# A change to a kernel

A Trainium2 kernel in Tile for eight cores. Each change is traced through the code before it is run; then its result is given, and at the end why.

## The reference

~~~python
import jax, jax.numpy as jnp
from jax import lax
import numpy as np
D_MODEL = 1024
BATCH = 1
SEQ = 2048
DEPTH = 1
HEAD_DIM = 64
N_HEADS = D_MODEL // HEAD_DIM
N_HEADS_A = N_HEADS // 2
N_KV_A = N_HEADS_A // 4
N_HEADS_B = N_HEADS - N_HEADS_A
N_KV_B = N_HEADS_B // 4
D_FF = 4 * D_MODEL
GRID_W = 64
BLOCK = 128
WINDOW = 128
N_BUCKETS = 32
MAX_DISTANCE = 128
ROPE_THETA = 10000.0
EPS = 1e-6
NEG_INF = -1e30
IN_WIDTHS = (N_HEADS_A * HEAD_DIM, N_KV_A * HEAD_DIM, N_KV_A * HEAD_DIM,
             N_HEADS_B * HEAD_DIM, N_KV_B * HEAD_DIM, N_KV_B * HEAD_DIM)
IN_TOTAL = sum(IN_WIDTHS)
kernel_name = "hybrid_axial_global_window_sink_encoder"
def rmsnorm(x, g):
    xf = x.astype(jnp.float32)
    y = xf * lax.rsqrt(jnp.mean(xf * xf, axis=-1, keepdims=True) + EPS)
    return (y * g.astype(jnp.float32)).astype(x.dtype)
def _rope_half(x, ang):
    cos = jnp.cos(ang).astype(x.dtype)
    sin = jnp.sin(ang).astype(x.dtype)
    x1, x2 = jnp.split(x, 2, axis=-1)
    return jnp.concatenate([x1 * cos - x2 * sin, x2 * cos + x1 * sin], axis=-1)
def axial_rope(x, row, col):
    half = HEAD_DIM // 2
    nf = half // 2
    freqs = ROPE_THETA ** (-jnp.arange(nf, dtype=jnp.float32) / nf)
    ang_r = row.astype(jnp.float32)[:, None] * freqs[None, :]
    ang_c = col.astype(jnp.float32)[:, None] * freqs[None, :]
    return jnp.concatenate([_rope_half(x[..., :half], ang_r),
                            _rope_half(x[..., half:], ang_c)], axis=-1)
def t5_bucket(rel):
    nb = N_BUCKETS // 2
    ret = (rel > 0).astype(jnp.int32) * nb
    n = jnp.abs(rel)
    max_exact = nb // 2
    nf = jnp.maximum(n, 1).astype(jnp.float32)
    large = max_exact + (jnp.log(nf / max_exact) / np.float32(np.log(MAX_DISTANCE / max_exact))
                         * (nb - max_exact)).astype(jnp.int32)
    large = jnp.minimum(large, nb - 1)
    return ret + jnp.where(n < max_exact, n, large)
def global_axial_gqa(q, k, v, gq, gk):
    bsz, s_len = q.shape[0], q.shape[1]
    rows = s_len // GRID_W
    row = jnp.repeat(jnp.arange(rows, dtype=jnp.int32), GRID_W)
    col = jnp.tile(jnp.arange(GRID_W, dtype=jnp.int32), rows)
    q = rmsnorm(q, gq).transpose(0, 2, 1, 3)
    k = rmsnorm(k, gk).transpose(0, 2, 1, 3)
    v = v.transpose(0, 2, 1, 3)
    q = axial_rope(q, row, col)
    k = axial_rope(k, row, col)
    grp = N_HEADS_A // N_KV_A
    nblk = s_len // BLOCK
    qb = jnp.moveaxis(q.reshape(bsz, N_KV_A, grp, nblk, BLOCK, HEAD_DIM), 3, 0)
    scale = HEAD_DIM ** -0.5
    def one_block(qblk):
        s = jnp.einsum('bkgqd,bksd->bkgqs', qblk, k).astype(jnp.float32) * scale
        p = jax.nn.softmax(s, axis=-1).astype(v.dtype)
        return jnp.einsum('bkgqs,bksd->bkgqd', p, v)
    o = lax.map(one_block, qb)
    return o.transpose(1, 0, 4, 2, 3, 5).reshape(bsz, s_len, N_HEADS_A * HEAD_DIM)
def window_sink_gqa(q, k, v, sink, rel_table):
    bsz, s_len = q.shape[0], q.shape[1]
    grp = N_HEADS_B // N_KV_B
    nblk = s_len // BLOCK
    span = 3 * BLOCK
    qb = jnp.moveaxis(q.transpose(0, 2, 1, 3).reshape(bsz, N_KV_B, grp, nblk, BLOCK, HEAD_DIM), 3, 0)
    pad = ((0, 0), (0, 0), (BLOCK, BLOCK), (0, 0))
    kp = jnp.pad(k.transpose(0, 2, 1, 3), pad)
    vp = jnp.pad(v.transpose(0, 2, 1, 3), pad)
    a = jnp.arange(BLOCK, dtype=jnp.int32)
    c = jnp.arange(span, dtype=jnp.int32)
    rel = c[None, :] - BLOCK - a[:, None]
    band = jnp.abs(rel) <= WINDOW
    bias = rel_table[t5_bucket(rel)]
    bias = bias.transpose(2, 0, 1).reshape(N_KV_B, grp, BLOCK, span).astype(jnp.float32)
    sink_l = sink.reshape(N_KV_B, grp, 1).astype(jnp.float32)
    scale = HEAD_DIM ** -0.5
    def one_block(args):
        qblk, n = args
        start = n * BLOCK
        kblk = lax.dynamic_slice_in_dim(kp, start, span, axis=2)
        vblk = lax.dynamic_slice_in_dim(vp, start, span, axis=2)
        kpos = start - BLOCK + c
        valid = band & ((kpos >= 0) & (kpos < s_len))[None, :]
        s = jnp.einsum('bkgqd,bksd->bkgqs', qblk, kblk).astype(jnp.float32) * scale + bias
        s = jnp.where(valid, s, NEG_INF)
        m = jnp.maximum(jnp.max(s, axis=-1), sink_l)
        p = jnp.exp(s - m[..., None])
        denom = jnp.sum(p, axis=-1) + jnp.exp(sink_l - m)
        w = (p / denom[..., None]).astype(vblk.dtype)
        return jnp.einsum('bkgqs,bksd->bkgqd', w, vblk)
    o = lax.map(one_block, (qb, jnp.arange(nblk, dtype=jnp.int32)))
    return o.transpose(1, 0, 4, 2, 3, 5).reshape(bsz, s_len, N_HEADS_B * HEAD_DIM)
def setup_float32(seed: int = 0) -> dict:
    key = jax.random.key(0)
    ks = jax.random.split(key, 16)
    f32 = jnp.float32
    def gain(k, shape):
        return 1.0 + 0.02 * jax.random.normal(k, shape, f32)
    return {
        "x": jax.random.normal(ks[0], (BATCH, SEQ, D_MODEL), f32),
        "w_in": jax.random.normal(ks[1], (DEPTH, D_MODEL, IN_TOTAL), f32) * D_MODEL ** -0.5,
        "w_o": jax.random.normal(ks[2], (DEPTH, D_MODEL, D_MODEL), f32) * D_MODEL ** -0.5,
        "g_pre_mix": gain(ks[3], (DEPTH, D_MODEL)),
        "g_post_mix": gain(ks[4], (DEPTH, D_MODEL)),
        "q_norm_a": gain(ks[5], (DEPTH, HEAD_DIM)),
        "k_norm_a": gain(ks[6], (DEPTH, HEAD_DIM)),
        "sink_b": 0.5 * jax.random.normal(ks[7], (DEPTH, N_HEADS_B), f32),
        "rel_bias": 0.5 * jax.random.normal(ks[8], (N_BUCKETS, N_HEADS_B), f32),
        "g_pre_ffn": gain(ks[9], (DEPTH, D_MODEL)),
        "w_ffn_up": jax.random.normal(ks[10], (DEPTH, D_MODEL, D_FF), f32) * D_MODEL ** -0.5,
        "w_ffn_down": jax.random.normal(ks[11], (DEPTH, D_FF, D_MODEL), f32) * D_FF ** -0.5,
        "g_post_ffn": gain(ks[12], (DEPTH, D_MODEL)),
    }
def reference_float32(x, w_in, w_o, g_pre_mix, g_post_mix, q_norm_a, k_norm_a, sink_b, rel_bias,
              g_pre_ffn, w_ffn_up, w_ffn_down, g_post_ffn):
    bsz, s_len, _ = x.shape
    split_idx = [int(i) for i in np.cumsum(IN_WIDTHS)[:-1]]
    for l in range(DEPTH):
        h = rmsnorm(x, g_pre_mix[l])
        proj = h @ w_in[l]
        qa, ka, va, qb, kb, vb = jnp.split(proj, split_idx, axis=-1)
        qa = qa.reshape(bsz, s_len, N_HEADS_A, HEAD_DIM)
        ka = ka.reshape(bsz, s_len, N_KV_A, HEAD_DIM)
        va = va.reshape(bsz, s_len, N_KV_A, HEAD_DIM)
        qb = qb.reshape(bsz, s_len, N_HEADS_B, HEAD_DIM)
        kb = kb.reshape(bsz, s_len, N_KV_B, HEAD_DIM)
        vb = vb.reshape(bsz, s_len, N_KV_B, HEAD_DIM)
        out_a = global_axial_gqa(qa, ka, va, q_norm_a[l], k_norm_a[l])
        out_b = window_sink_gqa(qb, kb, vb, sink_b[l], rel_bias)
        mix = jnp.concatenate([out_a, out_b], axis=-1) @ w_o[l]
        x = x + rmsnorm(mix, g_post_mix[l])
        h = rmsnorm(x, g_pre_ffn[l])
        u = jax.nn.relu(h @ w_ffn_up[l])
        f = (u * u) @ w_ffn_down[l]
        x = x + rmsnorm(f, g_post_ffn[l])
    return x
_drawn_inputs = setup_float32
def setup_float32(seed=0):
    import zlib
    import numpy as np
    out = dict(_drawn_inputs(seed))
    spreads = {}
    factors = {'g_post_mix': 10.369,
     'q_norm_a': 8.0,
     'k_norm_a': 8.0,
     'sink_b': 64.0,
     'g_pre_ffn': 37.899,
     'g_post_ffn': 59.894}
    for name, (base, spread) in spreads.items():
        noise = np.random.default_rng([zlib.crc32(name.encode()), seed]).standard_normal(out[name].shape)
        drawn = base * np.exp(spread * noise) if base else spread * noise
        out[name] = __import__('jax').numpy.asarray(drawn.astype(out[name].dtype))
    for name, factor in factors.items():
        out[name] = (out[name] * factor).astype(out[name].dtype)
    return out
def setup_inputs():
    return {k: jnp.asarray(v).astype(jnp.bfloat16) for k, v in setup_float32(0).items()}
def reference(**inputs):
    out = reference_float32(**{k: v.astype(jnp.float32) for k, v in inputs.items()})
    return jax.tree.map(lambda v: v.astype(jnp.bfloat16), out)
~~~

## The kernel

This version passes the check below.

~~~python
import numpy as np
import ml_dtypes
import concourse.bass as bass
import concourse.tile as tile
from concourse import mybir
from concourse.libnrt import PhysicalAddress
from concourse.replica_groups import get_dma_mask_from_physical, logical_to_physical_core_id
F32 = mybir.dt.float32
BF = mybir.dt.bfloat16
FH = mybir.dt.float16
AF = mybir.ActivationFunctionType
OP = mybir.AluOpType
AX = mybir.AxisListType
GROUPS = [list(range(8))]
EPS = 1e-6
NEG = -1e30
KSC = 256.0
TWO_KSC = float(np.array([KSC, KSC], np.float16).view(np.float32)[0])
WD_FREE = 2
def input_shard_spec():
    return {"x": (None, ("core_a", "core_b", "hbm"), None)}
def _rope_tables():
    freqs = 10000.0 ** (-np.arange(16, dtype=np.float64) / 16)
    s = np.arange(2048)
    ar = (s // 64)[:, None] * freqs[None, :]
    ac = (s % 64)[:, None] * freqs[None, :]
    c = np.concatenate([np.cos(ar), np.cos(ar), np.cos(ac), np.cos(ac)], 1)
    sn = np.concatenate([-np.sin(ar), np.sin(ar), -np.sin(ac), np.sin(ac)], 1)
    return np.stack([c, sn], 1).astype(np.float32)
def _bucket_onehot():
    e = np.zeros((33, 512), np.float32)
    i = np.arange(512)
    rel = i - 255
    n = np.abs(rel)
    nf = np.maximum(n, 1).astype(np.float32)
    large = 8 + (np.log(nf / np.float32(8)) / np.float32(np.log(16.0)) * 8).astype(np.int32)
    large = np.minimum(large, 15)
    b = (rel > 0) * 16 + np.where(n < 8, n, large)
    inb = n <= 128
    e[b[inb], i[inb]] = 1.0
    e[32, ~inb] = NEG
    return np.ascontiguousarray(e[:, ::-1]).astype(ml_dtypes.bfloat16)
def _edge_masks():
    m = np.zeros((8, 128, 2), np.float32)
    m[0, :, 0] = NEG
    m[7, :, 1] = NEG
    return m
KB = 1024
def kernel(tc, ins, outs):
    nc = tc.nc
    V, A, G, T, SY = nc.vector, nc.scalar, nc.gpsimd, nc.tensor, nc.sync
    out = outs[0]
    rope_d = nc.inline_tensor(_rope_tables(), name="rope_tab")
    oneh_d = nc.inline_tensor(_bucket_onehot(), name="bucket_oh")
    edge_d = nc.inline_tensor(_edge_masks(), name="edge_mask")
    vt_d = nc.dram_tensor("vt_scratch", [8, 512], BF)
    pid = nc.gpsimd.partition_id()
    with tc.sbuf_pool(name="pers", bufs=1) as pp, \
            tc.psum_pool(name="ps_s", bufs=1) as pss, \
            tc.psum_pool(name="ps_t", bufs=3) as pst, \
            tc.psum_pool(name="ps_v", bufs=1) as psv, \
            tc.sbuf_pool(name="work", bufs=2) as wk, \
            tc.sbuf_pool(name="map", bufs=1) as xp:
        cursor = [0]
        def xt(shape, dt, name, bufs=1, at=None):
            size = int(np.prod(shape[1:])) * (4 if dt == F32 else 2)
            size = (size + 31) // 32 * 32
            if at is None:
                at = cursor[0]
                cursor[0] += size * bufs
            return xp.tile(shape, dt, name=name, offset=at, bufs=bufs)
        turn = [0]
        def stile(slot=None):
            if slot is None:
                slot = turn[0]
                turn[0] = 1 - slot
            return pss.tile([128, 2, 512], F32, name=f"s{slot}", tag=f"s{slot}")
        def ttile(shape, dt=F32, name="t"):
            return pst.tile(shape, dt, name=name, tag="st")
        A.preload_act_table_set("natural_log_exp_and_others")
        x = pp.tile([128, 2, 1024], BF, name="x")
        idh = pp.tile([128, 128], FH, name="idh")
        idb = pp.tile([128, 128], BF, name="idb")
        flip = pp.tile([128, 128], BF, name="flip")
        idm = pp.tile([128, 128], BF, name="idm")
        gpm = pp.tile([128, 1024], BF, name="gpm")
        gff = pp.tile([128, 1024], BF, name="gff")
        gpf = pp.tile([128, 1024], BF, name="gpf")
        snk = pp.tile([128, 8], BF, name="snk")
        snkp = pp.tile([128, 4, 2], F32, name="snkp")
        nsnkp = pp.tile([128, 4, 2], F32, name="nsnkp")
        two = pp.tile([128, 1], F32, name="two")
        eps = pp.tile([128, 1], F32, name="eps")
        x1 = [pp.tile([128, 1024], F32, name=f"x1_{t}") for t in range(2)]
        u2 = [pp.tile([128, 32, 128], BF, name=f"u2_{t}") for t in range(2)]
        h2T = [pp.tile([128, 8, 128], BF, name=f"h2T_{t}") for t in range(2)]
        evA = xt([128, 8, 772], FH, "evA")
        QA0 = [xt([128, 4, 128], FH, f"QA0_{t}") for t in range(2)]
        QA1 = [xt([128, 4, 128], FH, f"QA1_{t}") for t in range(2)]
        Qb = [xt([128, 4, 128], BF, f"Qb_{t}") for t in range(2)]
        Mx = [xt([128, 4, 128], BF, f"Mx_{t}") for t in range(2)]
        stgB = xt([128, 2, 2, 128], BF, "stgB")
        hal = [xt([128, 2, 128], BF, f"hal{i}") for i in range(2)]
        BT = xt([128, 8, 5, 128], BF, "BT")
        att = [xt([128, 1024], BF, f"att_{t}") for t in range(2)]
        wo = xt([128, 8, 1024], BF, "wo")
        pbase = cursor[0]
        cursor[0] += 5 * KB + 3 * KB + 3 * KB
        ATT_END = cursor[0]
        def ptile(name="p"):
            return xp.tile([128, 512], BF, name=name, offset=pbase, bufs=5, tag="p")
        def petile(name="pe"):
            return xp.tile([128, 2, 384], BF, name=name, offset=pbase + 5 * KB, bufs=2, tag="pe")
        def pTtile(name="pT"):
            return xp.tile([128, 2, 3, 128], BF, name=name, offset=pbase + 8 * KB, bufs=2, tag="pT")
        win = xt([128, 8, 1536], BF, "win")
        xT = [xt([128, 8, 128], FH, f"xT{t}") for t in range(2)]
        g8 = xt([8, 128], BF, "g8")
        g8T = xt([128, 8], F32, "g8T")
        dg = [xt([128, 128], FH, f"dg{t}") for t in range(2)]
        stgV = xt([128, 260], FH, "stgV")
        stgK = xt([128, 256], FH, "stgK")
        rope = xt([128, 2, 2, 64], F32, "rope")
        gq = xt([128, 64], BF, "gq")
        gk = xt([128, 64], BF, "gk")
        gqs = xt([128, 64], BF, "gqs")
        gks = xt([128, 64], BF, "gks")
        edge = xt([128, 2], F32, "edge")
        oneh = xt([33, 512], BF, "oneh")
        taug = xt([33, 8], BF, "taug")
        taup = xt([33, 8], BF, "taup")
        vts = xt([8, 512], BF, "vts")
        warm = xt([128, 512], BF, "warm")
        junk = xt([128, 2, 1024], BF, "junk")
        CQ = xt([128, 2, 64], F32, "CQ")
        SQ = xt([128, 2, 8, 64], F32, "SQ")
        CK = xt([128, 2, 64], F32, "CK")
        SK = xt([128, 2, 2, 64], F32, "SK")
        kr = xt([128, 2, 128], FH, "kr")
        kvb = xt([128, 2, 256], BF, "kvb")
        qbr = xt([128, 2, 4, 2, 64], BF, "qbr")
        qr = xt([128, 2, 4, 2, 64], FH, "qr")
        q1 = xt([128, 512], F32, "q1")
        sqf = xt([128, 2, 512], F32, "sqf")
        raf = xt([128, 2, 512], F32, "raf")
        rbf = xt([128, 2, 512], F32, "rbf")
        sqk = xt([128, 2, 128], F32, "sqk")
        rak = xt([128, 2, 128], F32, "rak")
        rbk = xt([128, 2, 128], F32, "rbk")
        ss = xt([128, 2], F32, "ss")
        rx = xt([128, 2], F32, "rx")
        EARLY_END = cursor[0]
        EN = mybir.EngineType
        order = tc.manual_schedule(engines={EN.PE, EN.Pool, EN.DVE, EN.Activation, EN.SP})
        order.__enter__()
        xin = ins["x"][0].rearrange("(t p) d -> p t d", p=128)
        wv = ins["w_in"][0].rearrange("(k p) f -> p k f", p=128)
        SY.dma_start(out=x[:, 0, :], in_=xin[:, 0, :])
        SY.dma_start(out=g8[:], in_=ins["g_pre_mix"][0].rearrange("(k p) -> k p", p=128))
        SY.dma_start(out=x[:, 1, :], in_=xin[:, 1, :])
        SY.dma_start(out=taug[0:32, :], in_=ins["rel_bias"][:, :])
        SY.dma_start(out=oneh[:], in_=oneh_d[:, :])
        for k in (0, 4):
            SY.dma_start(out=win[:, k:k + 4, 0:256], in_=wv[:, k:k + 4, 512:768])
        SY.dma_start(out=gk[:], in_=ins["k_norm_a"][0].partition_broadcast(128))
        SY.dma_start(out=gq[:], in_=ins["q_norm_a"][0].partition_broadcast(128))
        SY.dma_start(out=win[:, :, 512:1024], in_=wv[:, :, 0:512])
        SY.dma_start(out=win[:, :, 256:512], in_=wv[:, :, 1280:1536])
        def make_ident(dst, base, step, fill=1.0):
            G.memset(dst[:], 0.0)
            G.affine_select(out=dst[:], in_=dst[:], compare_op=OP.not_equal, fill=fill,
                            base=base, pattern=[[step, 128]], channel_multiplier=1)
        make_ident(idh, 0, -1)
        make_ident(idb, 0, -1)
        V.memset(warm[:], 0.0)
        V.memset(eps[:], EPS)
        V.memset(taug[32:33, :], 1.0)
        V.memset(two[:].bitcast(FH), KSC)
        A.copy(evA[64:128, :, 0:256].bitcast(F32), two[64:128].unsqueeze(2).to_broadcast([64, 8, 128]))
        V.memset(evA[0:64, :, 256:512].bitcast(F32), TWO_KSC)
        V.memset(stgV[:].bitcast(BF), 1.0)
        G.dma_start(out=rope[:], in_=rope_d[bass.ds(pid * 256, 256), :, :].rearrange("(t p) a d -> p t a d", p=128))
        G.dma_start(out=edge[:], in_=edge_d[bass.ds(pid, 1), :, :].rearrange("o p a -> (o p) a"))
        G.dma_start(out=snk[:], in_=ins["sink_b"][0].partition_broadcast(128))
        make_ident(flip, -127, 1)
        def clear(t):
            G.memset(QA0[t][64:128], 0.0)
            G.memset(QA1[t][0:64], 0.0)
            G.memset(Mx[t][:], 0.0)
        def warm_up(n):
            wps = ttile([128, 512], name="wps")
            for i in range(n):
                T.matmul(wps[:], lhsT=warm[:, 0:128], rhs=warm[:], start=True, stop=True)
        def rstd(dst, ssq, n):
            A.activation(dst, ssq, AF.Ln, bias=eps[:], scale=1.0 / n)
            A.activation(dst, dst, AF.Exp, scale=-0.5)
        exch = tc.collective(replica_groups=GROUPS, shared_outs=[hal[0][:], hal[1][:], evA[:]], sems=3)
        cc = exch.__enter__()
        G.tensor_copy(taup[:].rearrange("k (g s) -> k g s", s=2), taug[:].rearrange("k (s g) -> k g s", s=2))
        warm_up(8)
        A.activation(junk[:, 0], x[:, 0, :], AF.Square, accum_out=ss[:, 0:1])
        V.scalar_tensor_tensor(out=junk[:, 1], in0=x[:, 1, :], scalar=1.0, in1=x[:, 1, :], op0=OP.mult, op1=OP.mult,
                               accum_out=ss[:, 1:2])
        pg = ttile([128, 8], BF, name="pg")
        T.transpose(pg[:], g8[:], idb[0:8, 0:8])
        warm_up(3)
        for t in range(2):
            rstd(rx[:, t:t + 1], ss[:, t:t + 1], 1024)
            V.tensor_scalar(dg[t][:], idh[:], rx[:, t:t + 1], None, OP.mult)
        V.tensor_copy(g8T[:], pg[:])
        def bias_rows():
            pvt = ttile([8, 512])
            T.matmul(pvt[:], lhsT=taup[:], rhs=oneh[:], start=True, stop=True)
            A.copy(vts[:], pvt[:])
            SY.dma_start(out=vt_d[:, :], in_=vts[:])
            SY.dma_start(out=win[:, 0:4, 1024:1536], in_=wv[:, 0:4, 768:1280])
        def load_bias(E, h):
            return (E.dma_start(out=BT[:, h:h + 4, 1:3, :],
                                in_=bass.AP(vt_d, h * 512 + 1, [[1, 128], [512, 4], [1, 256]])),
                    E.dma_start(out=BT[:, h:h + 4, 4, :],
                                in_=bass.AP(vt_d, h * 512 + 257, [[1, 128], [512, 4], [1, 128]])))
        for t in range(2):
            for hf in range(2):
                pt = ttile([128, 4, 128])
                for k in range(4):
                    kk = hf * 4 + k
                    T.matmul(pt[:, k, :], lhsT=x[:, t, kk * 128:(kk + 1) * 128], rhs=dg[t][:], start=True, stop=True)
                V.tensor_tensor(xT[t][:, hf * 4:hf * 4 + 4, :], pt[:],
                                g8T[:, hf * 4:hf * 4 + 4].unsqueeze(2).to_broadcast([128, 4, 128]), OP.mult)
            if t == 0:
                bias_rows()
        def proj(ps, c0, w):
            for t, k in [(t, k) for t in range(2) for k in range(8)]:
                T.matmul(ps[:, t, 0:w], lhsT=xT[t][:, k, :], rhs=win[:, k, c0:c0 + w], start=k == 0, stop=k == 7)
        def proj1(ps, t, c0, ks):
            for k in ks:
                T.matmul(ps, lhsT=xT[t][:, k, :], rhs=win[:, k, c0:c0 + 512], start=k == 0, stop=k == 7)
        def swap_g(dst, g):
            for b in range(2):
                G.tensor_copy(dst[:].rearrange("p (a b c) -> p a b c", b=2, c=16)[:, :, b, :],
                              g[:].rearrange("p (a b c) -> p a b c", b=2, c=16)[:, :, 1 - b, :])
        swap_g(gks, gk)
        G.tensor_tensor(CK[:], rope[:, :, 0, :], gk[:].unsqueeze(1).to_broadcast([128, 2, 64]), OP.mult)
        for h in range(2):
            G.tensor_tensor(SK[:, :, h, :], rope[:, :, 1, :], gks[:].unsqueeze(1).to_broadcast([128, 2, 64]), OP.mult)
        swap_g(gqs, gq)
        G.tensor_scalar_mul(gq[:], gq[:], 0.125)
        G.tensor_scalar_mul(gqs[:], gqs[:], 0.125)
        G.tensor_tensor(CQ[:], rope[:, :, 0, :], gq[:].unsqueeze(1).to_broadcast([128, 2, 64]), OP.mult)
        def sin_q(t):
            G.tensor_tensor(SQ[:, t], rope[:, t, 1, :].unsqueeze(1).to_broadcast([128, 8, 64]),
                            gqs[:].unsqueeze(1).to_broadcast([128, 8, 64]), OP.mult)
        sin_q(0)
        pka = ttile([128, 2, 128])
        proj(pka, 0, 128)
        A.activation(sqk[:], pka[:], AF.Square)
        warm_up(2)
        psq0 = psv.tile([128, 512], F32, name="psq0", tag="pv")
        proj1(psq0[:], 0, 512, range(8))
        ms = wk.tile([128, 4], F32, name="msk")
        V.tensor_reduce(ms[:], sqk[:].rearrange("p t (h d) -> p (t h) d", d=64), AX.X, OP.add)
        rsk = wk.tile([128, 4], F32, name="rsk")
        rstd(rsk[:], ms[:], 64)
        V.tensor_tensor(rak[:].rearrange("p t (h d) -> p t h d", d=64), pka[:].rearrange("p t (h d) -> p t h d", d=64),
                        CK[:].unsqueeze(2).to_broadcast([128, 2, 2, 64]), OP.mult)
        for b in range(2):
            V.tensor_tensor(rbk[:].rearrange("p t (g b c) -> p t g b c", b=2, c=16)[:, :, :, b, :],
                            pka[:].rearrange("p t (g b c) -> p t g b c", b=2, c=16)[:, :, :, 1 - b, :],
                            SK[:].rearrange("p t h (a b c) -> p t (h a) b c", b=2, c=16)[:, :, :, b, :], OP.mult)
        V.tensor_tensor(rak[:], rak[:], rbk[:], OP.add)
        V.tensor_tensor(kr[:].rearrange("p t (h d) -> p (t h) d", d=64), rak[:].rearrange("p t (h d) -> p (t h) d", d=64),
                        rsk[:].unsqueeze(2).to_broadcast([128, 4, 64]), OP.mult)
        pk = ttile([128, 2, 128], FH)
        for t in range(2):
            T.transpose(pk[:, t, :], kr[:, t, :], idh[:])
        staged = A.copy(stgK[:], pk[:].rearrange("p t c -> p (t c)"))
        A.activation(sqf[:, 0], psq0[:], AF.Square)
        iA = 0
        for s in range(2):
            lo = s * 64
            iA += cc.remote_dma_broadcast_einops(evA[lo:lo + 64, :, s * 256:(s + 1) * 256], stgK[lo:lo + 64],
                                                 remote_sem=cc.sems[1], repeat="R p f -> S p R f")
        def after(inst, dep):
            tc.add_manual_dep(inst.ins, dep.ins.name,
                              mybir.DependencyInfo(mybir.DependencyClass.Sync, mybir.DependencyReason.DATA),
                              reason="bulk load behind the gather")
        after(SY.dma_start(out=win[:, 4:8, 1024:1536], in_=wv[:, 4:8, 768:1280]), staged)
        load_bias(SY, 0)
        ps = stile()
        proj(ps, 128, 384)
        def left_edge(h):
            V.tensor_scalar(BT[:, h:h + 4, 3, :], BT[:, h:h + 4, 4, :], edge[:, 0:1], None, OP.add)
        ms = [wk.tile([128, 8], F32, name="ms") for t in range(2)]
        rs = [wk.tile([128, 8], F32, name="rs") for t in range(2)]
        def rope_q(E, t, q, between=None):
            E.tensor_tensor(raf[:, t].rearrange("p (h d) -> p h d", d=64), q.rearrange("p (h d) -> p h d", d=64),
                            CQ[:, t].unsqueeze(1).to_broadcast([128, 8, 64]), OP.mult)
            for b in range(2):
                E.tensor_tensor(rbf[:, t].rearrange("p (g b c) -> p g b c", b=2, c=16)[:, :, b, :],
                                q.rearrange("p (g b c) -> p g b c", b=2, c=16)[:, :, 1 - b, :],
                                SQ[:, t].rearrange("p h (a b c) -> p (h a) b c", b=2, c=16)[:, :, b, :], OP.mult)
            if between:
                between()
            E.tensor_tensor(raf[:, t], raf[:, t], rbf[:, t], OP.add)
        def norm_q(E, t):
            E.tensor_tensor(qr[:, t].rearrange("p g s d -> p s g d"),
                            raf[:, t].rearrange("p (s g d) -> p s g d", s=2, d=64),
                            rs[t][:].rearrange("p (s g) -> p s g", s=2).unsqueeze(3).to_broadcast([128, 2, 4, 64]),
                            OP.mult)
        def qa_place(t, gs, copy):
            pq = ttile([128, len(gs), 128], FH)
            for g in gs:
                T.transpose(pq[:, g - gs[0], :], qr[:, t, g].rearrange("p s d -> p (s d)"), idh[:])
            copy(QA0[t][0:64, gs[0]:gs[-1] + 1, :], pq[0:64])
            copy(QA1[t][64:128, gs[0]:gs[-1] + 1, :], pq[64:128])
        def qb_place(t):
            pq = ttile([128, 4, 128], BF)
            for g in range(4):
                T.transpose(pq[:, g, :], qbr[:, t, g].rearrange("p s d -> p (s d)"), idb[:])
            A.copy(Qb[t][:], pq[:])
        def qb_scale(t, ps):
            A.activation(qbr[:, t].rearrange("p g s d -> p s g d"),
                         ps.rearrange("p (s g d) -> p s g d", s=2, d=64), AF.Copy, scale=0.125)
        def mean0():
            V.tensor_reduce(ms[0][:], sqf[:, 0].rearrange("p (h d) -> p h d", d=64), AX.X, OP.add)
            rstd(rs[0][:], ms[0][:], 64)
        rope_q(V, 0, psq0[:], mean0)
        norm_q(V, 0)
        A.copy(kvb[:], ps[:, :, 128:384])
        A.copy(stgV[:].bitcast(BF).rearrange("p (t s d) -> p t s d", s=2, d=65)[:, :, :, 0:64],
               ps[:, :, 0:128].rearrange("p t (s d) -> p t s d", d=64))
        psb0, psq1 = stile()[:, 0, :], stile()[:, 0, :]
        proj1(psb0, 0, 1024, range(4))
        pk = ttile([128, 2, 2, 128])
        for t in range(2):
            T.matmul(pk[:, 1 - t, 0, :], lhsT=kvb[:, t, 0:128], rhs=flip[:], start=True, stop=True)
        for t in range(2):
            T.matmul(pk[:, 1 - t, 1, :], lhsT=flip[:], rhs=kvb[:, t, 128:256], start=True, stop=True)
        edges = A.copy(stgB[:], pk[:])
        for d in load_bias(SY, 4):
            after(d, edges)
        G.tensor_copy(snkp[:], snk[:].rearrange("p (s g) -> p g s", s=2))
        G.tensor_scalar_mul(nsnkp[:], snkp[:], -1.0)
        make_ident(idm, 0, -1, -1.0 / KSC)
        clear(0)
        clear(1)
        for arm in tc.SwitchCoreId([mybir.EngineType.Pool]):
            rank = arm.logical % 8
            phys = [logical_to_physical_core_id(arm.logical - rank + r, arm.node_id_4) for r in range(8)]
            for side, peer in ((0, (rank + 1) % 8), (1, (rank + 7) % 8)):
                pa = PhysicalAddress.from_phys(phys[peer])
                cc.remote_dma(hal[side][:], stgB[:, side], remote_sem=cc.sems[0], pid=pa.pnc, routing_id=pa.rid,
                              dma_engine_mask=get_dma_mask_from_physical(phys[rank], phys[peer]))
        for arm in tc.SwitchCoreId([mybir.EngineType.Pool]):
            rank = arm.logical % 8
            phys = [logical_to_physical_core_id(arm.logical - rank + r, arm.node_id_4) for r in range(8)]
            total = sum(bin(get_dma_mask_from_physical(phys[p], phys[rank])).count("1")
                        for p in ((rank + 1) % 8, (rank + 7) % 8))
            cc.wait_inc(cc.sems[0], total, acquire=[hal[0][:], hal[1][:]], expected_ns=3000)
        iV = cc.remote_dma_broadcast_einops(evA[:, :, 512:772], stgV[:], remote_sem=cc.sems[2], repeat="R p f -> S p R f")
        cc.wait_inc(cc.sems[1], iA, acquire=[evA[:, :, 0:512]])
        arrived = cc.wait_inc(cc.sems[2], iV, acquire=[evA[:, :, 512:772]])
        exch.__exit__(None, None, None)
        sin_q(1)
        qa_place(0, (0, 1), V.tensor_copy)
        qa_place(0, (2, 3), A.copy)
        proj1(psq1, 1, 512, range(4))
        sq8 = sqf[:, 1].rearrange("p (h d) -> p h d", d=64)
        def second_q():
            A.copy(q1[:], psq1)
            rope_q(G, 1, q1[:])
            G.tensor_tensor(sqf[:, 1], q1[:], q1[:], OP.mult)
            w = 32
            while w:
                G.tensor_tensor(sq8[:, :, 0:w], sq8[:, :, 0:w], sq8[:, :, w:2 * w], OP.add)
                w //= 2
        def norm1():
            rstd(rs[1][:], sq8[:, :, 0], 64)
            norm_q(G, 1)
        late = []
        def late_qb(n):
            if not late:
                late.append(psv.tile([128, 512], F32, name="psb1", tag="pv"))
            for k in range(len(late) - 1, len(late) - 1 + n):
                proj1(late[0][:], 1, 1024, (k,))
                late.append(k)
            if len(late) == 9:
                qb_scale(1, late[0][:])
        def kv_b(blk):
            return hal[0] if blk == 0 else hal[1] if blk == 3 else stgB[:, 2 - blk]
        after(SY.dma_start(out=wo[:], in_=ins["w_o"][0].rearrange("(k p) f -> p k f", p=128)), arrived)
        after(SY.dma_start(out=gpm[:], in_=ins["g_post_mix"][0].partition_broadcast(128)), arrived)
        after(SY.dma_start(out=gff[:], in_=ins["g_pre_ffn"][0].partition_broadcast(128)), arrived)
        evA_bf = evA[:].bitcast(BF)
        def v_of(kt, s):
            c = 512 + (kt % 2) * 130 + s * 65
            return evA_bf[:, kt // 2, c:c + 65]
        bst = {}
        def b_front(t, g, slot=None):
            if g == 0:
                bst[t] = (wk.tile([128, 8, 64], F32, name="bo", bufs=1),
                          wk.tile([128, 4, 2], F32, name="nmb"), wk.tile([128, 4, 2], F32, name="dnb"))
            pv, nm, dn = bst[t]
            sb = stile(slot)
            own, far = (slice(0, 256), slice(256, 384)) if t == 0 else (slice(128, 384), slice(0, 128))
            if t == 0:
                for s in range(2):
                    T.matmul(sb[:, s, 0:384], lhsT=idb[:], rhs=BT[:, g * 2 + s, 1:4, :],
                             start=True, stop=False, skip_group_check=True)
            for s in range(2):
                lo = s * 64
                T.matmul(sb[:, s, own], lhsT=Qb[t][lo:lo + 64, g, :], rhs=stgB[lo:lo + 64, :, 0, :],
                         start=t == 1, stop=t == 1, skip_group_check=True)
            for s in range(2):
                lo = s * 64
                T.matmul(sb[:, s, far], lhsT=Qb[t][lo:lo + 64, g, :], rhs=hal[t][lo:lo + 64, 0, :],
                         start=t == 1, stop=True, skip_group_check=True)
            mx = wk.tile([128, 2], F32, name="mxb")
            if t == 0:
                V.tensor_reduce(mx[:], sb[:, :, 0:384], AX.X, OP.max)
                V.scalar_tensor_tensor(out=nm[:, g, :], in0=mx[:], scalar=-1.0, in1=nsnkp[:, g, :],
                                       op0=OP.mult, op1=OP.min)
            else:
                sf = [sb[:, s, 0:384].rearrange("p (b c) -> p b c", b=3) for s in range(2)]
                for s in range(2):
                    V.tensor_tensor_reduce(out=sf[s], in0=sf[s], in1=BT[:, g * 2 + s, 0:5:2, :], scale=1.0,
                                           scalar=snkp[:, g, s:s + 1], op0=OP.add, op1=OP.max,
                                           accum_out=mx[:, s:s + 1])
                V.tensor_scalar(nm[:, g, :], mx[:], -1.0, None, OP.mult)
            pe = petile()
            for s in range(2):
                A.activation(pe[:, s, :], sb[:, s, 0:384], AF.Exp, bias=nm[:, g, s:s + 1],
                             accum_out=dn[:, g, s:s + 1])
            bst[t, g] = pe
            if g == 3:
                es = wk.tile([128, 4, 2], F32, name="esb")
                G.tensor_tensor(es[:], snkp[:], nm[:], OP.add)
                A.activation(es[:], es[:], AF.Exp)
                G.tensor_tensor(dn[:], dn[:], es[:], OP.add)
        def b_turn(t, g):
            pe = bst[t, g]
            pt = ttile([128, 2, 3, 128], BF)
            for s in range(2):
                for b in range(3):
                    T.transpose(pt[:, s, b, :], pe[:, s, b * 128:(b + 1) * 128], idb[:])
            pT = pTtile()
            (V.tensor_copy if t else A.copy)(pT[:], pt[:])
            bst[t, g] = pT
        def b_pv(t, g):
            bo, nm, dn = bst[t]
            pT = bst[t, g]
            pv = ttile([128, 2, 64])
            for s in range(2):
                for b in range(3):
                    T.matmul(pv[:, s, :], lhsT=pT[:, s, b, :], rhs=kv_b(t + 2 - b)[:, 1, s * 64:(s + 1) * 64],
                             start=(s == 0 and b == 0), stop=(s == 1 and b == 2), skip_group_check=True)
            (V.tensor_copy if t else A.copy)(bo[:, g * 2:g * 2 + 2, :], pv[:])
            if g < 3:
                return
            rec = wk.tile([128, 8], F32, name="recb")
            V.reciprocal(rec[:], dn[:].rearrange("p g s -> p (g s)"))
            for s in range(2):
                G.tensor_tensor(att[t][:, 512 + s * 256:768 + s * 256].rearrange("p (g d) -> p g d", d=64),
                                bo[:].rearrange("p (g s) d -> p g s d", s=2)[:, :, s, :],
                                rec[:].rearrange("p (g s) -> p g s", s=2)[:, :, s].unsqueeze(2).to_broadcast([128, 4, 64]),
                                OP.mult)
        mxs = {}
        def s_chunk(t, u, i, single=False, slot=None):
            if i == 0:
                mxs[t, u] = wk.tile([128, 2, 2, 4], F32, name="mxc")
            mxc = mxs[t, u]
            gi, c = divmod(i, 4)
            g = u * 2 + gi
            if single:
                sp = [psv.tile([128, 512], F32, name="sv", tag="pv")[:], ttile([128, 512])[:]]
            else:
                both = stile(slot)
                sp = [both[:, 1 - s, :] for s in range(2)]
            T.matmul(sp[0], lhsT=QA0[t][0:64, g, :], rhs=evA[0:64, 2 * c:2 * c + 2, 0:256],
                     start=True, stop=True)
            T.matmul(sp[1], lhsT=QA1[t][64:128, g, :], rhs=evA[64:128, 2 * c:2 * c + 2, 256:512],
                     start=True, stop=True)
            if single:
                for s in range(2):
                    V.tensor_reduce(mxc[:, gi, 1 - s, c:c + 1], sp[s], AX.X, OP.max)
            else:
                V.tensor_reduce(mxc[:, gi, :, c:c + 1], both[:], AX.X, OP.max)
            if i < 7:
                return
            gs = slice(u * 2, u * 2 + 2)
            V.tensor_reduce(Mx[t][:, gs, 0:65:64], mxc[:], AX.X, OP.max)
        def s_place(t, u):
            gs = slice(u * 2, u * 2 + 2)
            pr = ttile([128, 2, 128])
            for gi in range(2):
                T.matmul(pr[:, gi, :], lhsT=Mx[t][:, u * 2 + gi, :], rhs=idm[:], start=True, stop=True)
            A.copy(QA0[t][64:65, gs, :], pr[64:65])
            A.copy(QA1[t][0:1, gs, :], pr[0:1])
        ps_ = {}
        def st_step(t, u, kt):
            gs = slice(u * 2, u * 2 + 2)
            st = ttile([128, 512])
            r, b = kt // 2, (kt % 2) * 128
            T.matmul(st[:, 0:256], lhsT=evA[:, r, b:b + 128], rhs=QA0[t][:, gs, :],
                     start=True, stop=True)
            T.matmul(st[:, 256:512], lhsT=evA[:, r, 256 + b:384 + b], rhs=QA1[t][:, gs, :],
                     start=True, stop=True)
            p = ptile()
            A.activation(p[:], st[:], AF.Exp)
            ps_[t, u, kt] = p
        def pv_step(t, u, kt):
            if kt == 0:
                ps_[t, u] = psv.tile([128, 4, 65], F32, name="pva", tag="pv")
            pv, p = ps_[t, u], ps_[t, u, kt]
            for j in range(4):
                T.matmul(pv[:, j, :], lhsT=p[:, j * 128:(j + 1) * 128], rhs=v_of(kt, j // 2),
                         start=(kt == 0 and j == 0), stop=(kt == 15 and j == 3), skip_group_check=True)
            if kt < 15:
                return
            gs = slice(u * 2, u * 2 + 2)
            rec = wk.tile([128, 2, 2], F32, name="reca")
            V.reciprocal(rec[:], pv[:].rearrange("p (s g) d -> p s g d", s=2)[:, :, :, 64])
            V.tensor_tensor(att[t][:, 0:512].rearrange("p (s g d) -> p s g d", s=2, d=64)[:, :, gs, :],
                            pv[:].rearrange("p (s g) d -> p s g d", s=2)[:, :, :, 0:64],
                            rec[:].unsqueeze(3).to_broadcast([128, 2, 2, 64]), OP.mult)
        LAG = 3
        def soft(unit, extra):
            for kt in range(16 + LAG):
                if kt < 16:
                    st_step(*unit, kt)
                for e in extra.get(kt, ()):
                    e()
                if kt >= LAG:
                    pv_step(*unit, kt - LAG)
        def plan(*parts):
            d = {}
            for kt, fn, *args in parts:
                d.setdefault(kt, []).append(lambda fn=fn, args=args: fn(*args))
            return d
        mixs = {}
        def mix_turn(t, half):
            if t not in mixs:
                mixs[t] = wk.tile([128, 8, 128], BF, name="aT", bufs=1)
            aT = mixs[t]
            pt = ttile([128, 4, 128], BF)
            for k in range(4):
                T.transpose(pt[:, k, :], att[t][:, (half * 4 + k) * 128:(half * 4 + k + 1) * 128], idb[:])
            V.tensor_copy(aT[:, half * 4:half * 4 + 4, :], pt[:])
        def mix_mm(t, ks):
            if ks[0] == 4:
                mixs[t, 0] = stile(0 if t == 0 else 1)
            aT, ps = mixs[t], mixs[t, 0]
            for k in ks:
                for n in range(2):
                    T.matmul(ps[:, n, :], lhsT=aT[:, k, :], rhs=wo[:, k, n * 512:(n + 1) * 512],
                             start=k == 4, stop=k == 3)
        def mix_norm(t):
            psf_ = mixs[t, 0][:].rearrange("p n c -> p (n c)")
            jk = wk.tile([128, 1024], BF, name="jk", bufs=1)
            s2 = wk.tile([128, 1], F32, name="s2")
            A.activation(jk[:], psf_, AF.Square, accum_out=s2[:])
            rs = wk.tile([128, 1], F32, name="rs1")
            rstd(rs[:], s2[:], 1024)
            tmp = wk.tile([128, 1024], F32, name="tmp", bufs=1)
            V.scalar_tensor_tensor(out=tmp[:], in0=psf_, scalar=rs[:], in1=gpm[:], op0=OP.mult, op1=OP.mult)
            V.tensor_tensor(x1[t][:], tmp[:], x[:, t, :], OP.add)
        def mix_norm2(t):
            jk2 = wk.tile([128, 1024], BF, name="jk", bufs=1)
            s3 = wk.tile([128, 1], F32, name="s3")
            if t == 0:
                V.scalar_tensor_tensor(out=jk2[:], in0=x1[t][:], scalar=1.0, in1=x1[t][:], op0=OP.mult, op1=OP.mult,
                                       accum_out=s3[:])
            else:
                A.activation(jk2[:], x1[t][:], AF.Square, accum_out=s3[:])
            rs2 = wk.tile([128, 1], F32, name="rs2")
            rstd(rs2[:], s3[:], 1024)
            mixs[t, 1] = h2 = wk.tile([128, 1024], BF, name="h2", bufs=1)
            V.scalar_tensor_tensor(out=h2[:], in0=x1[t][:], scalar=rs2[:], in1=gff[:], op0=OP.mult, op1=OP.mult)
        def mix_h2T(t):
            h2 = mixs[t, 1]
            pt = ttile([128, 8, 128], BF)
            for k in range(8):
                T.transpose(pt[:, k, :], h2[:, k * 128:(k + 1) * 128], idb[:])
            V.tensor_copy(h2T[t][:], pt[:])
        ups = {}
        def up_piece(t, q, f, slot=None):
            if f == 0:
                ups[t, q] = stile(slot)
            ps = ups[t, q]
            ff = q * 8 + f
            for k in range(8):
                T.matmul(ps[:, f // 4, (f % 4) * 128:(f % 4 + 1) * 128],
                         lhsT=wup[ff // 4][:, k, (f % 4) * 128:(f % 4 + 1) * 128], rhs=h2T[t][:, k, :],
                         start=k == 0, stop=k == 7)
            if f == 7:
                r = wk.tile([128, 8, 128], BF, name="r")
                A.activation(r[:], ps[:].rearrange("p a (f c) -> p (a f) c", f=4), AF.Relu)
                V.tensor_tensor(u2[t][:, q * 8:(q + 1) * 8, :], r[:], r[:], OP.mult)
        def up_block(t, q, slot=None):
            for f in range(8):
                up_piece(t, q, f, slot)
        def ffn_down(t, between=None):
            if t == 0:
                ps = stile()
                parts = [(0, ps[:, 0, :]), (512, ps[:, 1, :])]
                order = [(n, ff) for ff in range(32) for n in range(2)]
            else:
                last = psv.tile([128, 512], F32, name="last", tag="pv")
                parts = [(0, stile()[:, 0, :]), (512, stile()[:, 0, 0:256]), (768, last[:, 0:256])]
                order = [(n, ff) for n in range(3) for ff in range(32)]
            for i, (n, ff) in enumerate(order):
                if i == 48 and between:
                    between()
                c, ps = parts[n]
                T.matmul(ps, lhsT=u2[t][:, ff, :], rhs=wdn[ff // 4][:, ff % 4, c:c + ps.shape[-1]],
                         start=ff == 0, stop=ff == 31)
            return parts
        def tail(t, parts):
            fg = [wk.tile([128, 512], F32, name=f"fg{n}", bufs=1) for n in range(2)]
            jk = wk.tile([128, 1024], BF, name="jk", bufs=1)
            s2 = [wk.tile([128, 1], F32, name=f"s2t{n}") for n in range(len(parts))]
            for n, (c, ps) in enumerate(parts):
                w = ps.shape[-1]
                A.activation(jk[:, c:c + w], ps, AF.Square, accum_out=s2[n][:])
                V.tensor_tensor(fg[c // 512][:, c % 512:c % 512 + w], ps, gpf[:, c:c + w], OP.mult)
            sm = s2[0]
            for n in range(1, len(parts)):
                nxt = wk.tile([128, 1], F32, name=f"sm{n}")
                G.tensor_tensor(nxt[:], sm[:], s2[n][:], OP.add)
                sm = nxt
            rs = wk.tile([128, 1], F32, name="rs1")
            rstd(rs[:], sm[:], 1024)
            o = [wk.tile([128, 512], BF, name=f"o{n}") for n in range(2)]
            for n in range(2):
                V.scalar_tensor_tensor(out=o[n][:], in0=fg[n][:], scalar=rs[:],
                                       in1=x1[t][:, n * 512:(n + 1) * 512], op0=OP.mult, op1=OP.add)
            return o
        wdv = ins["w_ffn_down"][0].rearrange("(f p) d -> p f d", p=128)
        s_chunk(0, 0, 0, True)
        proj1(psb0, 0, 1024, range(4, 8))
        qb_scale(0, psb0)
        left_edge(0)
        s_chunk(0, 0, 1, True)
        qb_place(0)
        s_chunk(0, 0, 2, True)
        proj1(psq1, 1, 512, range(4, 8))
        second_q()
        b_front(0, 0)
        b_front(0, 1)
        left_edge(4)
        s_chunk(0, 0, 3, True)
        b_turn(0, 0)
        b_front(0, 2)
        b_turn(0, 1)
        b_pv(0, 0)
        s_chunk(0, 0, 4, True)
        b_front(0, 3)
        s_chunk(0, 0, 5, False, 1)
        b_turn(0, 2)
        b_pv(0, 1)
        late_qb(3)
        s_chunk(0, 0, 6, False, 1)
        s_chunk(0, 0, 7, False, 0)
        late_qb(2)
        b_turn(0, 3)
        norm1()
        late_qb(3)
        turn[0] = 1
        s_chunk(0, 1, 0)
        s_place(0, 0)
        b_pv(0, 2)
        s_chunk(0, 1, 1)
        b_pv(0, 3)
        G.tensor_scalar(BT[:, :, 0, :], BT[:, :, 1, :], edge[:, 1:2], None, OP.add)
        order.__exit__(None, None, None)
        order = tc.manual_schedule(engines={EN.PE, EN.Pool})
        order.__enter__()
        soft((0, 0), plan((2, qa_place, 1, (0, 1, 2, 3), A.copy), (9, qb_place, 1), *[(2 * j - 3, s_chunk, 0, 1, j) for j in range(2, 8)],
                          (13, s_chunk, 1, 0, 0), (15, s_chunk, 1, 0, 1), (17, s_place, 0, 1)))
        wuv = ins["w_ffn_up"][0].rearrange("(k p) f -> p k f", p=128)
        wup = []
        for q in range(8):
            w = xt([128, 8, 512], BF, f"wup{q}", at=ATT_END + q * 8 * KB)
            after(SY.dma_start(out=w[:], in_=wuv[:, :, q * 512:(q + 1) * 512]), arrived)
            wup.append(w)
        after(SY.dma_start(out=gpf[:], in_=ins["g_post_ffn"][0].partition_broadcast(128)), arrived)
        soft((0, 1), plan(*[(2 * j - 3, s_chunk, 1, 0, j) for j in range(2, 8)], (12, mix_turn, 0, 1),
                          (13, s_chunk, 1, 1, 0), (15, s_chunk, 1, 1, 1), (17, s_place, 1, 0)))
        soft((1, 0), plan((0, s_chunk, 1, 1, 2, False, 0), (1, mix_turn, 0, 0),
                          *[(2 * j - 5, s_chunk, 1, 1, j, False, 1) for j in range(3, 8)],
                          (2, mix_mm, 0, (4, 5)), (4, mix_mm, 0, (6, 7)), (6, mix_mm, 0, (0, 1)),
                          (8, mix_mm, 0, (2, 3)), (9, mix_norm, 0), (13, s_place, 1, 1), (14, mix_norm2, 0)))
        soft((1, 1), plan((5, mix_h2T, 0),
                          *[(k, b_front, 1, g, 1) for g, k in enumerate((2, 6, 9, 12))],
                          *[(k, b_turn, 1, g) for g, k in enumerate((6, 9, 12, 15))],
                          *[(k, b_pv, 1, g) for g, k in enumerate((8, 11, 14, 17))],
                          *[(f + 6, up_piece, 0, 0, f, 0) for f in range(8)],
                          *[(f + 14, up_piece, 0, 1, f, 0) for f in range(5)]))
        up_piece(0, 1, 5)
        up_piece(0, 1, 6)
        mix_turn(1, 1)
        mix_turn(1, 0)
        up_piece(0, 1, 7)
        mix_mm(1, (4, 5, 6, 7, 0, 1, 2, 3))
        mix_norm(1)
        mix_norm2(1)
        turn[0] = 0
        wdn = []
        for c in range(8):
            at = ATT_END + 64 * KB + c * 8 * KB if c < WD_FREE else (c - WD_FREE) * 8 * KB
            w = xt([128, 4, 1024], BF, f"wdn{c}", at=at)
            after(SY.dma_start(out=w[:], in_=wdv[:, c * 4:(c + 1) * 4, :]), arrived)
            wdn.append(w)
        for q in (2, 3):
            up_block(0, q)
        o0 = tail(0, ffn_down(0, lambda: mix_h2T(1)))
        for q in range(4):
            up_block(1, q)
        o1 = tail(1, ffn_down(1))
        order.__exit__(None, None, None)
        SIDES = (range(1, 4), range(4, 8))
        recv = [[[xt([128, len(rs_), 512], BF, f"recv{t}{n}{i}", at=ATT_END + t * 16 * KB + n * 8 * KB + i * 3 * KB)
                  for i, rs_ in enumerate(SIDES)] for n in range(2)] for t in range(2)]
        ov = out[0].rearrange("(r t p) (n c) -> t n p r c", t=2, p=128, n=2)
        bufs = [b[:] for rt in recv for rn in rt for b in rn]
        with tc.collective(replica_groups=GROUPS, shared_outs=bufs, sems=8) as cc:
            for t, o in enumerate((o0, o1)):
                for arm in tc.SwitchCoreId([EN.Pool]):
                    rank = arm.logical % 8
                    phys = [logical_to_physical_core_id(arm.logical - rank + r, arm.node_id_4) for r in range(8)]
                    masks = [get_dma_mask_from_physical(p, phys[0]) for p in phys]
                    if rank:
                        pa = PhysicalAddress.from_phys(phys[0])
                        i = int(rank >= 4)
                        for n in range(2):
                            cc.remote_dma(recv[t][n][i][:, rank - SIDES[i][0], :], o[n][:],
                                          remote_sem=cc.sems[4 * t + 2 * n + i],
                                          pid=pa.pnc, routing_id=pa.rid, dma_engine_mask=masks[rank])
                    else:
                        if t == 0:
                            cc.wait_entry_barrier(synchronizes=bufs)
                        for n in range(2):
                            for i, rs_ in enumerate(SIDES):
                                cc.wait_inc(cc.sems[4 * t + 2 * n + i], sum(bin(masks[r]).count("1") for r in rs_),
                                            acquire=[recv[t][n][i][:]])
                for arm in tc.SwitchCoreId([EN.SP]):
                    if arm.logical % 8 == 0:
                        for n in range(2):
                            SY.dma_start(out=ov[t, n][:, 0, :], in_=o[n][:])
                        for n in range(2):
                            SY.dma_start(out=ov[t, n][:, 1:4], in_=recv[t][n][0][:])
                            SY.dma_start(out=ov[t, n][:, 4:8], in_=recv[t][n][1][:])
~~~

## The check

Each version is built for the chip and then run in the instruction-level simulator with its race detector on. The run must end, and the outputs must be finite and agree with the reference within bounds. A version can fail by a data race, a semaphore race, a deadlock, NaN or inf, wrong values, a read of memory that it has not written, or a refusal by the build. The simulator fills memory that was never written with NaN and refuses most reads of bytes that still belong to an earlier tile. Tile gives a tile its slot at its first write; tiles of one tag take their slots in the order in which the code first writes them, while other ready work may be reordered; a deadlock over slots is found when the kernel is built.

## Change 1, to the kernel above

~~~diff
--- before.py
+++ after.py
@@ -149,6 +149,8 @@
         rbk = xt([128, 2, 128], F32, "rbk")
         ss = xt([128, 2], F32, "ss")
         rx = xt([128, 2], F32, "rx")
+        QN = xt([128, 2, 128], FH, "QN")
+        half = [xt([128, 512], F32, f"half{i}") for i in range(2)]
         EARLY_END = cursor[0]
         EN = mybir.EngineType
         order = tc.manual_schedule(engines={EN.PE, EN.Pool, EN.DVE, EN.Activation, EN.SP})
@@ -273,8 +275,8 @@
         pk = ttile([128, 2, 128], FH)
         for t in range(2):
             T.transpose(pk[:, t, :], kr[:, t, :], idh[:])
+        A.activation(sqf[:, 0], psq0[:], AF.Square)
         staged = A.copy(stgK[:], pk[:].rearrange("p t c -> p (t c)"))
-        A.activation(sqf[:, 0], psq0[:], AF.Square)
         iA = 0
         for s in range(2):
             lo = s * 64
@@ -313,6 +315,7 @@
                 T.transpose(pq[:, g - gs[0], :], qr[:, t, g].rearrange("p s d -> p (s d)"), idh[:])
             copy(QA0[t][0:64, gs[0]:gs[-1] + 1, :], pq[0:64])
             copy(QA1[t][64:128, gs[0]:gs[-1] + 1, :], pq[64:128])
+            return pq
         def qb_place(t):
             pq = ttile([128, 4, 128], BF)
             for g in range(4):
@@ -362,7 +365,9 @@
         arrived = cc.wait_inc(cc.sems[2], iV, acquire=[evA[:, :, 512:772]])
         exch.__exit__(None, None, None)
         sin_q(1)
-        qa_place(0, (0, 1), V.tensor_copy)
+        pq = qa_place(0, (0, 1), V.tensor_copy)
+        A.activation(QN[0:64], pq[0:64, 0:2], AF.Copy, scale=-1.0)
+        A.activation(QN[64:128], pq[64:128, 0:2], AF.Copy, scale=-1.0)
         qa_place(0, (2, 3), A.copy)
         proj1(psq1, 1, 512, range(4))
         sq8 = sqf[:, 1].rearrange("p (h d) -> p h d", d=64)
@@ -466,7 +471,7 @@
                                 OP.mult)
         mxs = {}
         def s_chunk(t, u, i, single=False, slot=None):
-            if i == 0:
+            if (t, u) not in mxs:
                 mxs[t, u] = wk.tile([128, 2, 2, 4], F32, name="mxc")
             mxc = mxs[t, u]
             gi, c = divmod(i, 4)
@@ -487,8 +492,29 @@
                 V.tensor_reduce(mxc[:, gi, :, c:c + 1], both[:], AX.X, OP.max)
             if i < 7:
                 return
-            gs = slice(u * 2, u * 2 + 2)
-            V.tensor_reduce(Mx[t][:, gs, 0:65:64], mxc[:], AX.X, OP.max)
+            s_max(t, u)
+        def s_pair(t, u, gi, i):
+            if (t, u) not in mxs:
+                mxs[t, u] = wk.tile([128, 2, 2, 4], F32, name="mxc")
+                G.memset(mxs[t, u][:], -3.0e38)
+            mxc = mxs[t, u]
+            g = u * 2 + gi
+            tiles = []
+            for s, lo, Q in ((0, 0, QA0), (1, 64, QA1)):
+                a, b = ttile([128, 512]), psv.tile([128, 512], F32, name="sv", tag="pv")
+                K = [evA[lo:lo + 64, c * 2:c * 2 + 2, s * 256:(s + 1) * 256] for c in (2 * i, 2 * i + 1)]
+                T.matmul(a[:], lhsT=Q[t][lo:lo + 64, g, :], rhs=K[0], start=True, stop=False)
+                T.matmul(a[:], lhsT=QN[lo:lo + 64, g, :], rhs=K[1], start=False, stop=True)
+                T.matmul(b[:], lhsT=Q[t][lo:lo + 64, g, :], rhs=K[1], start=True, stop=True)
+                A.activation(half[s][:], a[:], AF.Relu)
+                tiles.append(b)
+            for s in range(2):
+                V.tensor_tensor_reduce(out=half[s][:], in0=tiles[s][:], in1=half[s][:], scale=1.0, scalar=-3.0e38,
+                                       op0=OP.add, op1=OP.max, accum_out=mxc[:, gi, s, i:i + 1])
+            if gi == 1 and i == 1:
+                s_max(t, u)
+        def s_max(t, u):
+            V.tensor_reduce(Mx[t][:, u * 2:u * 2 + 2, 0:65:64], mxs[t, u][:], AX.X, OP.max)
         def s_place(t, u):
             gs = slice(u * 2, u * 2 + 2)
             pr = ttile([128, 2, 128])
@@ -636,31 +662,27 @@
                                        in1=x1[t][:, n * 512:(n + 1) * 512], op0=OP.mult, op1=OP.add)
             return o
         wdv = ins["w_ffn_down"][0].rearrange("(f p) d -> p f d", p=128)
-        s_chunk(0, 0, 0, True)
+        s_pair(0, 0, 0, 0)
         proj1(psb0, 0, 1024, range(4, 8))
         qb_scale(0, psb0)
         left_edge(0)
-        s_chunk(0, 0, 1, True)
+        s_pair(0, 0, 0, 1)
         qb_place(0)
-        s_chunk(0, 0, 2, True)
+        s_pair(0, 0, 1, 0)
         proj1(psq1, 1, 512, range(4, 8))
         second_q()
         b_front(0, 0)
         b_front(0, 1)
         left_edge(4)
-        s_chunk(0, 0, 3, True)
+        s_pair(0, 0, 1, 1)
         b_turn(0, 0)
         b_front(0, 2)
         b_turn(0, 1)
         b_pv(0, 0)
-        s_chunk(0, 0, 4, True)
+        late_qb(3)
         b_front(0, 3)
-        s_chunk(0, 0, 5, False, 1)
         b_turn(0, 2)
         b_pv(0, 1)
-        late_qb(3)
-        s_chunk(0, 0, 6, False, 1)
-        s_chunk(0, 0, 7, False, 0)
         late_qb(2)
         b_turn(0, 3)
         norm1()
~~~

### Trace

1. Hunks in order.
   - New SBUF tiles: `QN` (FH [128,2,128]) and `half` (two F32 [128,512]).
   - The ScalarE square of `psq0` moves ahead of the `stgK` copy.
   - `qa_place` returns `pq`, and two ScalarE copies with scale -1 write `QN`.
   - `s_chunk` creates `mxc` by key test and ends in `s_max`.
   - New `s_pair` uses tags `st` (3 banks) and `pv` (1 bank), `half`, and a Pool memset of `mxc`.
   - The main sequence for unit (0,0) becomes four `s_pair` calls in place of eight `s_chunk` calls; `late_qb(3)` moves up.

2. Space. `ATT_END` sums to 64576 bytes. The early tiles ran to 133152; `QN` adds 512 and `half` 4096, giving 137760. The map already reaches `ATT_END + 80 KB` = 146496 through `wdn1`, so its maximum does not grow. The new bytes lie under `wdn0` (130112 to 138304), first written long after the last `s_pair`.

3. ScalarE reorder. Does the square of `psq0` ahead of `staged` make a cycle? `proj1(psq0[:], 0, 512, range(8))` precedes the `pk` transposes on TensorE and needs no `stgK`. The square only needs those matmuls, so ScalarE advances.

4. `QN`. `pq` has shape [128,2,128] in FH, so `pq[0:64, 0:2]` matches `QN[0:64]`, and likewise for the upper half. PSUM is a legal ScalarE source and SBUF the destination. Both halves are written before the first `s_pair`, which reads g = 0 and 1 only. Negating fp16 is exact.

5. The arithmetic of `s_pair`. For i=0, c is 0 and 1, so `evA` ranks 0:2 and 2:4; for i=1, c is 2 and 3, ranks 4:6 and 6:8. All 2048 keys are covered, 512 columns per matmul, one bank each. Tile `a` is Q·K0 with `start=True`, then plus (-Q)·K1 with `start=False`, with no other start in that bank between them. Then relu(a) + b = max(Q·K0, Q·K1), and `tensor_tensor_reduce` with add and max gives the row maximum. VectorE has one PSUM input (`tiles[s]`) and one SBUF input (`half[s]`), which the PSUM rule allows.

6. Can the single `pv` bank lock up? TensorE order is a0, a0, b0, a1, a1, b1. b1 needs b0 released; b0's last reader is the VectorE reduce for s=0, which reads b0 and `half[0]`. `half[0]` needs a0. Nothing there waits on b1, so although that reduce is written after b1's matmul, it is on another engine and runs first. Then b1 gets the bank. Row tiles 0 and 64 write separate tiles, hence separate banks at any moment; the bank's handover waits on the reduce.

7. The other `pv` users: `psq0` was read by the square and `rope_q(V, 0, ...)` before. `psb1` is first written in the moved `late_qb(3)`, after the last `s_pair` reduces have been traced. The counts 3, 2, 3 still total 8, so `len(late) == 9` triggers `qb_scale`. `pva` follows. The `st` tiles a0 and a1 are freed by the relus.

8. `s0` and `s1` turns. `psb0` is s1 and `psq1` is s0; `b_front` takes s1, s0, s1, s0 as before. The removed calls used explicit slots, so `turn` is unaffected, and `turn[0] = 1` follows anyway.

9. `mxc` contents. The Pool memset fills all 16 columns with -3.0e38; `s_pair` fills columns 0 and 1 of each (gi, s). Columns 2 and 3 stay at the neutral value, so no unwritten read occurs in `s_max`, which is called at gi=1, i=1, before `s_place(0, 0)`.

10. Is the head index of `mxc` the one that `s_max` expects? `s_chunk` single writes `mxc[:, gi, 1 - s, c:c + 1]`; the double form puts `sp[0]` (QA0) into `both[:, 1]`. So index 1 holds QA0's maximum and index 0 QA1's. `s_max` writes `Mx[t][:, ..., 0:65:64]`: index 0 to column 0, index 1 to column 64. `s_place` transposes, then copies `pr[64:65]` to `QA0[t][64:65]` and `pr[0:1]` to `QA1[t][0:1]`. QA0 therefore takes index 1.

11. `s_pair` writes `accum_out=mxc[:, gi, s, i:i + 1]`, with s=0 for QA0. Index 0 now holds QA0's maximum and index 1 QA1's. For unit (0,0), QA0 subtracts the maximum of QA1's head and the reverse: the two head groups' shifts are exchanged.

12. What does an exchanged shift do? Softmax divides by the sum through the ones column of V, so a finite shift cancels. The danger is range. `A.activation(p[:], st[:], AF.Exp)` overflows fp32 and bf16 above about 88.7, and underflows on the mirrored head.

13. Size of the scores. After the norm, q and k have rms near 8 over 64 dimensions because `q_norm_a` and `k_norm_a` are scaled by 8, so each norm is near 64 and a score is about 64·64/8 = 512 times a cosine. The cosine's spread is 1/8, so scores spread by about 64. The maximum over 2048 keys has a median near 210 and an upper tail falling by e about every 16, steeper further out.

14. Two heads' maxima for one query thus differ by some 20 to 25 typically. A gap above 88 has probability estimated near 0.002 per pair. Unit (0,0) has 2 groups × 128 rows × 8 cores = 2048 pairs, so a few such pairs are expected. In such a pair the head with the larger maximum gets inf in `p`; its denominator is inf, `V.reciprocal` gives 0, and inf · 0 is NaN. The other head's exponentials go below the normal range, possibly to zero, whose reciprocal is inf.

15. Units (0,1), (1,0) and (1,1) still use `s_chunk` with 1 - s and stay right. A NaN row in `att[0]` goes through the transposes and `wo` into the output.

16. Weighing. Space, slots, operands and order close. The exchanged index in `accum_out=mxc[:, gi, s, ...]` is certain; its visible effect depends on the data, since smaller gaps cancel. With the gains of 8, overflow in at least one of 2048 pairs is likely, so the forecast is inf and NaN from the exponential; a pass remains only if no gap is that wide.

Verdict before the run: it produces NaN or inf (chance of passing: 9 in 100).

### Result

The version produced NaN or inf.

~~~text
concourse.bass_interp.WorkerFailure: Worker process crashed during simulation: 2 (exit code 1), 3 (exit code 1), 4 (exit code 1), 5 (exit code 1), 6 (exit code 1)
Worker 2 raised bass_rust.NonfiniteError: dt.float32@t_2324_set:[[512, 128], [1, 512]]_acted has 1 nonfinite elements, 0.00152587890625%
(The other workers' errors are in this exception's `raised`, and on stderr.)
~~~

## Trying a fix

Step 11 names the exchanged index in `accum_out=mxc[:, gi, s, i:i + 1]`. Worker 2's float32 [[512, 128], [1, 512]] fits `p`'s Exp in `st_step`; 1 of 65536 elements is its 0.00152587890625%. Index `1 - s` must hold each maximum, as in `s_chunk`; no other call has this slip.

~~~diff
--- before.py
+++ after.py
@@ -511,5 +511,5 @@
             for s in range(2):
                 V.tensor_tensor_reduce(out=half[s][:], in0=tiles[s][:], in1=half[s][:], scale=1.0, scalar=-3.0e38,
-                                       op0=OP.add, op1=OP.max, accum_out=mxc[:, gi, s, i:i + 1])
+                                       op0=OP.add, op1=OP.max, accum_out=mxc[:, gi, 1 - s, i:i + 1])
             if gi == 1 and i == 1:
                 s_max(t, u)
~~~

QA0's maximum returns to index 1, column 64 of `Mx`, and row 64 of QA0, and QA1's takes index 0, so each exponent stays near or below zero. Shapes, slots and the instruction order are unchanged, and both indices are still filled. The remaining risk is a race or a value error that the earlier stop hid, which the trace gives little reason to expect. Chance of passing: 91 in 100.

The patched version passed the check.

The run confirms that the exchanged index caused the nonfinite value and that no second fault hid behind it in the simulator; the patched version was not run on a chip. The patch cures the fault: each head again subtracts its own maximum. It adds no order and gives up nothing of the change. Swapping the index in `s_max` instead would have broken the units that `s_chunk` still fills.

## Why change 1 failed

The order of the indices decides the case, and it comes from the code: `s_place` writes `pr[64:65]` into `QA0[t][64:65]`, so QA0's maximum has to lie at index 1 of `mxc`. Before the change `s_chunk` alone filled that tile, and its `1 - s` kept the order. On a chip the same exchanged shift would be computed, and the argument of Exp would be as large.

The trace in hindsight. The forecast was right. Steps 10 and 11 decided it, and they hold. Recounted: 64576 and 133152 bytes, 137760 after the additions, 16 columns of `mxc`, and 2 · 128 · 8 = 2048 pairs all hold. Step 14's "probability estimated near 0.002 per pair" is an estimate; the result settles only that a wide enough gap occurs. The NaN that steps 14 and 15 follow into the output was not run, because the checker stopped at a nonfinite activation. The patched version keeps the single `pv` bank, the slots and `QN`, so the closures of steps 3 to 9 stand for the simulator. One ground in step 8 is loose: of the eight removed `s_chunk` calls only those for i = 5, 6 and 7 named a slot, and the other five passed `True` for `single` and called no `stile`, so `turn` is unaffected all the same.

To carry over. When a second routine fills a statistics tile that an older routine also fills, check that both use the same index order by following one head's value to the row where it is consumed. Softmax cancels a wrong finite shift, so such an exchange shows only where the gap overflows or underflows the exponential.
